# A change to a kernel

A Trainium2 kernel in raw Bass. Each change is traced through the code before it is run; then its result is given, and at the end why.

## The inputs

From the reference program:

~~~python
D_MODEL = 1024
BATCH = 1
SEQ = 512
DEPTH = 2
GRID_W = 64
CTX_LEN = 256
EPS = 1e-6
POOL_WINDOWS = (2, 4, 8, 16)
POOL_GROUPS = len(POOL_WINDOWS)
POOL_GROUP_DIM = D_MODEL // 8
POOL_WIDTH = POOL_GROUPS * POOL_GROUP_DIM
SGU_HEADS = 4
SGU_HEAD_DIM = D_MODEL // 8
SGU_WIDTH = SGU_HEADS * SGU_HEAD_DIM
CHUNK = 128
AB_IN = 2 * POOL_WIDTH + 3 * SGU_WIDTH
AB_MIX = POOL_WIDTH + SGU_WIDTH
FNET_HEADS = 4
FNET_HEAD_DIM = D_MODEL // 8
FNET_WIDTH = FNET_HEADS * FNET_HEAD_DIM
MLA_HEADS = 8
QK_NOPE = 64
QK_ROPE = 32
V_DIM = 64
Q_LORA = D_MODEL // 4
KV_LORA = D_MODEL // 8
MLA_WIDTH = MLA_HEADS * V_DIM
CD_IN = 2 * FNET_WIDTH + Q_LORA + KV_LORA + QK_ROPE + MLA_WIDTH
CD_MIX = FNET_WIDTH + MLA_WIDTH
ROPE_AXIS = QK_ROPE // 2
ROPE_BASE = 10000.0
Q_BLOCK = 128
ALPHA = (2 * DEPTH) ** 0.25
BETA = (8 * DEPTH) ** -0.25
N_EVEN = (DEPTH + 1) // 2
N_ODD = DEPTH // 2
CHUNK_2 = 64
HEAD_DIM = 64
N_HEADS_TOTAL = D_MODEL // HEAD_DIM
N_HEADS_B = N_HEADS_TOTAL // 4
def setup_inputs(seed=0):
    out = dict(first_inputs(seed))
    for name, value in second_inputs(seed + 1).items():
        if name != "x":
            out[name + "_2"] = value
    return out
def setup_inputs(seed=0):
    import zlib
    import numpy as np
    out = dict(_drawn_inputs(seed))
    spreads = {}
    factors = {'ctx': 8.0,
     'c_ctx': 5.279,
     'ab_b_mod': 8.0,
     'ab_pool_scale': 8.0,
     'ab_sgu_b': 8.0,
     'cd_b_mod': 8.0,
     'cd_q_norm': 8.0,
     'cd_kv_norm': 8.0,
     'cd_w_q_up': 6.632,
     'diff_lambda_k1_2': 8.0,
     'rel_bias_2': 2.681}
    for name, (base, spread) in spreads.items():
        noise = np.random.default_rng([zlib.crc32(name.encode()), seed]).standard_normal(out[name].shape)
        drawn = base * np.exp(spread * noise) if base else spread * noise
        out[name] = __import__('jax').numpy.asarray(drawn.astype(out[name].dtype))
    for name, factor in factors.items():
        out[name] = (out[name] * factor).astype(out[name].dtype)
    return out
~~~

## The kernel

This version passes the check below. Parts that the changes do not touch are left out, as marked.

~~~python
from contextlib import ExitStack
import math
import numpy as np
import concourse.bass as bass
from concourse import mybir
F32 = mybir.dt.float32
F32R = mybir.dt.float32r
ACT = mybir.ActivationFunctionType
ALU = mybir.AluOpType
AX = mybir.AxisListType
P = 128
D = 1024
KT = D // P
# ... lines 14 to 17 left out
NC = LC // P
# ... lines 19 to 49 left out
class Signal:
    def __init__(self, sem, step=1):
        self.sem, self.step, self.count, self.values = sem, step, 0, {}
    def mark(self, event):
        self.count += self.step
        self.values[event] = self.count
        return self.sem, self.step
    def __getitem__(self, event):
        return self.sem, self.values.get(event, 1)
# ... lines 59 to 77 left out
def weight_plan():
    plan, number = [], {}
    def add(key, *what):
        number[key] = len(plan)
        plan.append(what)
    for ch in range(10):
        add(("ab_in", ch), "ab_w_in", 0, "cols", ch * CW, CW, True)
        if ch > 5:
            w, c0 = LATE_MOD[6 + ch]
            add(("mod", 14 + ch), w, 0, "cols", c0, CW, False)
    for part in ("ab_x", "ab_c"):
        for c in range(4):
            add((part, c), "ab_w_out", 0, "rows", 256 * c, 2, True)
    for ch, (c0, n) in enumerate(CD_CHUNKS):
        add(("cd_in", ch), "cd_w_in", 0, "cols", c0, n, True)
    for c in range(2):
        add(("fnet", c), "cd_fnet_w", 0, "fnet", 256 * c, 256, True)
    for c in range(4):
        add(("cd", c), "cd_w_out", 0, "rows", 256 * c, 2, True)
    for layer in range(DEPTH):
        for f in (1, 2):
            if f == 2:
                for c, (_, pieces) in enumerate(MIX_CHUNKS):
                    add(("mix_in", layer, c), "w_in_2", layer, "pieces", pieces, CW, True)
                for c in range(4):
                    add((("mix", layer), c), "w_out_2", layer, "rows", 256 * c, 2, True)
            for c in range(FF // CW):
                add(("gate", f, layer, c), f"ffn{f}_w_gate_2", layer, "cols", c * CW, CW, True)
                add(("up", f, layer, c), f"ffn{f}_w_up_2", layer, "cols", c * CW, CW, True)
            for c in (*range(FT // 2 - 3), FT // 2 - 2, FT // 2 - 1, FT // 2 - 3):
                add((("ffn", f, layer), c), f"ffn{f}_w_down_2", layer, "rows", 256 * c, 2, True)
    return plan, number
def mix_order():
    order, free, made = [], {"pe": 0.0, "act": 0.0, "dve": 0.0, "pool": 0.0}, {}
    def due(needs):
        return max([made.get(n, 1e9) for n in needs], default=0.0)
# ... lines 114 to 212 left out
    while product or any(heads) or any(streams):
# ... lines 214 to 217 left out
        if ready:
            _, _, what, n = min(ready, key=lambda c: c[1])
# ... lines 220 to 238 left out
def build(nc, A, out):
# ... lines 240 to 244 left out
    with ctx:
        signals = []
        def signal(name, step=1):
            signals.append(Signal(ctx.enter_context(nc.semaphore(name)), step))
            return signals[-1]
        vecs_landed, ident_landed = signal("vectors_landed", 16), signal("ident_landed", 16)
        x_landed, ctx_landed = signal("x_landed", 16), signal("ctx_landed", 16)
        raw_landed = [signal(f"raw_landed_{i}", 16) for i in range(2)]
        mod_landed = [signal(f"mod_w_landed_{i}", 16) for i in range(6)]
        late_landed = [signal(f"late_mod_landed_{i}", 16) for i in range(2)]
        pool_w_landed, sgu_w_landed, sgu_b_landed = (signal(f"{n}_landed", 16) for n in ("pool_w", "sgu_w", "sgu_b"))
        pre_g_landed = signal("pre_g_landed", 16)
        count_landed, post_g_landed = signal("inv_count_landed", 16), signal("post_g_landed", 16)
        g_row_landed, b_row_landed = signal("g_row_landed", 16), signal("b_row_landed", 16)
        dft_d_landed, dft_l_landed, mla_landed = (signal(f"{n}_landed", 16) for n in ("dft_d", "dft_l", "mla"))
        band_landed, stick_landed = signal("band_bias_landed", 16), signal("stick_consts_landed", 16)
        lam_landed, dist_landed = signal("lambda_consts_landed", 16), signal("distances_landed", 16)
        stored = signal("stored", 16)
        psum_full = signal("psum_full")
        w_hi_made, silu_c_made, mod_row_made = signal("w_hi_made"), signal("silu_c_made"), signal("mod_row_made")
        scaled_act, h_hi_made, ab_kept = signal("scaled_by_act"), signal("h_hi_made"), signal("ab_kept")
        gb_silu, gate_row_made, normed = signal("gb_silu_made"), signal("gate_row_made"), signal("normed")
        cd_kept, squared, f_cs_made = signal("cd_kept"), signal("squared"), signal("f_cs_made")
        v_made, k_made, q_made, keys_shared = (signal(n) for n in ("v_made", "k_made", "q_made", "keys_shared"))
        exp_made, probs_turned = signal("exp_made"), signal("probs_turned_by_act")
# ... lines 270 to 275 stand in the diff
        sgu_w_turned, diag_made, v_stats = signal("sgu_w_turned"), signal("gate_diag_made"), signal("v_stats_made")
        v_normed, u_gated_made, mixed = signal("v_normed"), signal("u_gated_made"), signal("mixed")
        biased, residual, kept_dve = signal("variance_biased"), signal("residual_step"), signal("latent_kept_by_dve")
        rope_step, maxed, turned_dve = signal("rope_step"), signal("row_max_made"), signal("probs_turned_by_dve")
        summed, gated, ff_lo_made = signal("reciprocal_made"), signal("up_gated"), signal("ff_lo_made")
        stick_dve = signal("stick_step_dve")
        attn_put, lam_made, weighed = signal("attention_put"), signal("lambda_made"), signal("maps_weighed")
        biased_in, ob_step = signal("scores_biased"), signal("subln_step")
        pool_biased = signal("mean_biased_by_pool")
        consts_set, zeroed, pooled = signal("consts_set"), signal("pool_in_zeroed"), signal("pooled")
        rsqrt_made, ln_made, masked, stick_cut = (signal(n) for n in ("rsqrt_made", "ln_made", "band_masked", "stick_masked"))
# ... lines 287 to 290 left out
        def full(event, n=BANK, off=0):
            return bank(bank_of.get(event, 0), n, off)
        def rows(event, p0, p1, n=BANK, off=0):
            b = bank_of.get(event, 0)
# ... lines 295 to 297 left out
        X = sb(ctx, "X", [P, NT, D])
        main_hi = sb(ctx, "h_hi", [P, KT, L], F32R)
        main_lo = sb(ctx, "h_lo", [P, KT, L], F32R)
# ... lines 301 to 310 left out
        ctx_hi, ctx_lo = sb(ctx_parts, "ctx_hi", [P, KT, LC], F32R), sb(ctx_parts, "ctx_lo", [P, KT, LC], F32R)
# ... lines 312 to 316 left out
        silu_c = sb(first, "silu_c", [P, KT, 32])
# ... lines 318 to 320 left out
        scale1 = sb(first, "one_plus_scale", [P, KT, 2])
# ... lines 322 to 326 left out
        mod_w = [sb(mod_scope, "mod_w", [P, KT, CW]) for _ in range(6)]
# ... lines 328 to 338 left out
        late_w = [t[:, 0:n, :].rearrange("p a b -> p (a b)")[:, 0:KT * CW].rearrange("p (k n) -> p k n", n=CW)
# ... lines 340 to 342 left out
        ab_g, ab_b = sb(ab_tail, "g_row", [P, D]), sb(ab_tail, "b_row", [P, D])
        scale_odd = sb(ab_tail, "one_plus_scale_odd", [P, KT, 2])
        ab_tail.close()
        ctx_scope.close()
        cd = ExitStack()
# ... lines 348 to 376 left out
        cd_g, cd_b = sb(cd_tail, "g_row", [P, D]), sb(cd_tail, "b_row", [P, D])
# ... lines 378 to 427 left out
        def shape_of(c):
            _, _, kind, _, n, _ = PLAN[c]
            return (2, D) if kind == "rows" else (4 if kind == "fnet" else KT, n)
        slot_of, slot_before, last_in, turns = {}, {}, {}, 0
        for key, c in CHUNK.items():
            if PLAN[c][5]:
                spare = key[1] - (FT // 2 if key[0][0] == "ffn" else 4) + 2 if key[0] == "cd" or key[0][0] in ("mix", "ffn") else -1
                slot_of[key] = 2 + spare if spare >= 0 else turns % 2
                turns += spare < 0
                slot_before[key] = last_in.get(slot_of[key])
                last_in[slot_of[key]] = key
        def weights(key):
            nk, n = shape_of(CHUNK[key])
            return [t[:, 0:nk * n].rearrange("p (k n) -> p k n", k=nk) for t in split_tiles(key)]
        def split_tiles(key):
            i = slot_of[key]
            if i < 2:
                return w_split[i]
            if key[0] == "cd":
                return cd_spare[i - 2]
            if key[0][0] == "mix":
                return mix_spare[i - 2]
            return [t[:, 4 * i - 8:4 * i - 4, :].rearrange("p k n -> p (k n)") for t in (ff_hi, ff_lo)]
        def stat(kind, i, a, b):
            t, width, base, n = {"rms": (stats, 3, 0, 4), "turn": (stats, 3, 12, 4), "v": (stats_first, 9, 0, 24),
                                 "ln": (stats_first, 16, 0, 10), "latent": (stats_first, 2, 160, 10), "mla": (stats_first, 4, 180, 16),
                                 "band": (stats_mix, 3, 0, 24), "diff": (stats_mix, 7, 72, 16), "ob": (stats_mix, 8, 184, 4)}[kind]
            return t[:, base + width * (i % n) + a:base + width * (i % n) + b]
        def mods(n):
            return (mod_ab, "ab_b_mod", n) if n < 12 else (mod_cd, "cd_b_mod", n - 12)
        work_order = [("xt", t, h) for t in range(NT + NC) for h in range(2)]
        work_order += [("gate", s, h) for s in range(2) for h in range(2)]
# ... lines 460 to 469 left out
        work_number = {event: i for i, event in enumerate(work_order)}
# ... lines 471 to 491 left out
        def sync_program(sp):
            loaded = [0]
            def raws_to(end):
                while loaded[0] < min(end + 1, len(PLAN)):
# ... lines 496 to 505 left out
                    if c > 1:
                        before = key_of[c - 2]
                        if before[0] == "mod":
                            sp.wait_ge(*psum_full["modp", before[1]])
                        else:
                            sp.wait_ge(*w_lo_made[before])
# ... lines 512 to 528 left out
            sp.dma_start(X[:, :, :], A["x"][0].rearrange("(t p) d -> p t d", p=P)).then_inc(*x_landed.mark("all"))
# ... lines 530 to 559 left out
            sp.dma_start(ab_g[:, :], A["ab_ln_g"][0].partition_broadcast(P)).then_inc(*g_row_landed.mark("ab"))
            sp.dma_start(ab_b[:, :], A["ab_ln_b"][0].partition_broadcast(P)).then_inc(*b_row_landed.mark("ab"))
# ... lines 562 to 572 left out
            sp.dma_start(cd_g[:, :], A["cd_ln_g"][0].partition_broadcast(P)).then_inc(*g_row_landed.mark("cd"))
            sp.dma_start(cd_b[:, :], A["cd_ln_b"][0].partition_broadcast(P)).then_inc(*b_row_landed.mark("cd"))
# ... lines 575 to 583 left out
            before = None
            for layer in range(DEPTH):
                for s in (("ffn", 1, layer), ("mix", layer), ("ffn", 2, layer)):
                    begin = CHUNK["mix_in", layer, 0] if s[0] == "mix" else CHUNK["gate", s[1], layer, 0]
                    if s[0] == "ffn":
                        raws_to(begin + 4)
                        sp.wait_ge(*residual["scaled", before or "cd", NT - 1])
                        gains(s, layer)
                    if s[0] == "mix":
                        raws_to(begin + 3)
                        sp.wait_ge(*psum_full["y", before, NT - 1])
# ... lines 595 to 598 left out
                        sp.wait_ge(*residual["normed", before, NT - 1])
# ... lines 600 to 607 left out
                    before = s
            raws_to(len(PLAN))
            for t in range(NT):
                sp.wait_ge(*residual["x", before, t])
                sp.dma_start(out[0, t * P:(t + 1) * P, :], X[:, t, :]).then_inc(*stored.mark("all"))
            sp.wait_ge(*stored["all"])
        def tensor_program(pe):
            holder = {}
            rot = Ring(range(8))
            def claim(b, event):
                if b in holder:
                    pe.wait_ge(*freed.get(holder[b], (psum_full.sem, 1)))
# ... lines 620 to 630 left out
            def begin(key):
                pe.wait_ge(*w_lo_made[key])
# ... lines 633 to 673 left out
            def rms_turn(s, t):
                for h in range(2):
                    b = claim(2 * t + h, ("rt", s, t, h))
                    if h == 0:
                        pe.wait_ge(*residual["scaled", s, t])
# ... lines 679 to 694 left out
            def down(s, nk, hi, lo, ready, follow):
                chunks = nk // 2
                last = [chunks - TAIL + c for c in range(TAIL)]
                for c in range(chunks - TAIL):
                    begin((s, c))
                    for i in range(NT):
                        m = down_part(s, nk, hi, lo, c, i, i * P, ready, c == 0)
                    done(m, ("chunk", s, c))
                    end((s, c))
                for i in range(NT):
                    order = last if i or chunks == TAIL else [last[0], last[2], last[3], last[1]]
                    for n, c in enumerate(order):
                        if i == 0:
                            pe.wait_ge(*w_lo_made[s, c])
                        m = down_part(s, nk, hi, lo, c, i, i * P, ready, chunks == TAIL and n == 0)
                        if n == TAIL - 1:
                            done(m, ("y", s, i))
                        elif i == NT - 1:
                            done(m, ("tail", s, c))
                        if i == NT - 1:
                            end((s, c))
                    if i and follow:
                        follow(i - 1)
                rot.at = 0
# ... lines 719 to 839 left out
            def x_follow(i):
                pe.wait_ge(*ln_made["ab_x", i])
                turn("xo", i, X[:, i, :], (2 * i, 2 * i + 1))
            def c_follow(i):
                pe.wait_ge(*ln_made["ab_c", i])
# ... lines 845 to 1009 left out
            def mixing(layer, before):
# ... lines 1011 to 1031 left out
                for step in MIX_ORDER:
# ... lines 1033 to 1038 left out
                    elif kind == "project":
# ... lines 1040 to 1042 left out
                        for k in range(4 * half_, 4 * half_ + 4):
                            m = mm3(bank(b), w[0][:, k, j * P:(j + 1) * P], w[1][:, k, j * P:(j + 1) * P], h_hi[0][:, k, :], h_lo[0][:, k, :],
                                    k == 0, k == KT - 1)
# ... lines 1046 to 1136 left out
                    elif kind == "out":
# ... lines 1138 to 1142 left out
                        m = down_part(s, KT, h_hi, h_lo, c, t, t * P, out_ready, c == 0)
# ... lines 1144 to 1152 left out
            before = "cd"
            for layer in range(DEPTH):
                ffn(1, layer, before, True)
                mixing(layer, ("ffn", 1, layer))
                ffn(2, layer, ("mix", layer), layer + 1 < DEPTH)
                before = ("ffn", 2, layer)
        def scalar_program(act):
            def spare_free(key):
                s = key[0]
# ... lines 1162 to 1165 left out
                else:
                    act.wait_ge(*psum_full["chunk", s, 2 * (slot_of[key] - 2) + 1])
            def split_hi(key):
                c = CHUNK[key]
                nk, n = shape_of(c)
                act.wait_ge(*raw_landed[c % 2][c])
                if slot_of[key] < 2 and slot_before[key]:
                    act.wait_ge(*psum_full["used", slot_before[key]])
                elif slot_of[key] > 1:
                    spare_free(key)
                act.activation(split_tiles(key)[0][:, 0:nk * n], raw[c % 2][:, 0:nk * n], ACT.Copy).then_inc(*w_hi_made.mark(key))
# ... lines 1177 to 1206 left out
                wv = work_tile(event)[:, :].rearrange("p (k n) -> p k n", k=4)
                act.wait_ge(*part_made["sum", event])
                act.activation(tokens(hi, slice(4, 8), off, P), wv, ACT.Copy).then_inc(*h_hi_made.mark(event))
            def split_hi_of(event, o, src, ready):
                act.wait_ge(*ready)
                act.activation(o, src, ACT.Copy).then_inc(*h_hi_made.mark(event))
            def gate_copy(event, s, h):
                copy(gate_rows[:, s, h * BANK:(h + 1) * BANK], event, full(event), gate_row_made)
            def normalize(s, t, tile):
                act.wait_ge(*residual["ln_bias", s, t])
# ... lines 1217 to 1223 stand in the diff
                               accum_out=stat("turn", t, 0, 1)).then_inc(*squared.mark(("turn", s, t)))
            def turn_hi(s, t):
                for h in range(2):
                    event = ("rt", s, t, h)
                    act.wait_ge(*psum_full[event])
                    act.activation(main_hi[:, 4 * h:4 * h + 4, t * P:(t + 1) * P], full(event).rearrange("p (k n) -> p k n", k=4),
                                   ACT.Copy).then_inc(*h_hi_made.mark(event))
            def residual_square(s, t):
                event = ("y", s, t)
                if t:
                    act.wait_ge(*residual["x", s, t - 1])
# ... lines 1235 to 1237 left out
            def down(s, nk, sink, more=True):
                first_chunk, chunks = CHUNK[s, 0], nk // 2
                for c in range(chunks - TAIL):
                    if c:
                        split_at(first_chunk + c + 1)
                for n in range(1, TAIL):
                    split_at(first_chunk + chunks - TAIL + n)
                for i in range(NT):
                    if i == NT - 1:
                        split_at(first_chunk + chunks)
                        split_at(first_chunk + chunks + 1)
                    if s != "cd":
                        sink(i)
                    if more and i:
                        turn_hi(s, i - 1)
                    if s == "cd":
                        sink(i)
                    if more and i < NT - 1:
                        turn_square(s, i)
# ... lines 1257 to 1326 left out
            down_first("ab_x", KT, NT, lambda i: normalize("ab_x", i, X[:, i, :]), x_follow)
            down_first("ab_c", KT, NC, lambda i: normalize("ab_c", i, CTX[:, i, :]), between=lambda c: x_follow(2 + c))
# ... lines 1329 to 1395 left out
            for n in range(len(seq) + 2):
                if n < len(seq):
# ... lines 1398 to 1401 left out
                    b = bank_of.get(("scores", hd, t, 0), 0)
                    act.activation(probs[n % 2][:, :], psum[:, b * BANK:b * BANK + LA], ACT.Exp, bias=stat("mla", n, 1, 2), scale=SC,
                                   accum_out=stat("mla", n, 2, 3)).then_inc(*exp_made.mark(("mla", hd, t)))
                    for r in range(2):
                        freed["scores", hd, t, r] = exp_made["mla", hd, t]
                if 0 <= n - 1 < len(seq):
                    event = ("pturn", *seq[n - 1], 0)
                    if n > 2:
                        act.wait_ge(*psum_full["pv", *seq[n - 3]])
                    copy(probsT[(n - 1) % 2][:, 0:BANK], event, full(event), probs_turned, ("mla", *seq[n - 1]))
                if n < len(seq) and seq[n][0] + 1 < HEADS and seq[n][1] in beside:
                    beside[seq[n][1]](seq[n][0] + 1)
# ... lines 1414 to 1420 stand in the diff
                        sink(half_)
                        if half_ == 0 and n == 0:
                            turn_square(before, 3)
                        if half_ == 0 and n == 1:
                            turn_hi(before, 3)
                        if half_ == 1 and n == 1:
                            split_at(split_after)
            def ffn(f, layer, before, more):
                s = ("ffn", f, layer)
                used = []
                def gate(k, half_, n):
                    event, u = ("gate", s, k, half_), len(used)
                    used.append((k, half_))
                    if u > 2:
                        act.wait_ge(*ff_lo_made["up", s, *used[u - 3]])
                    copy(work[u % 3][:, 0:n], event, full(event, n), silu_made, func=ACT.Silu)
                def up(k, half_, off, n):
                    event = ("up", s, k, half_)
                    act.wait_ge(*gated[event])
                    act.activation(ff_hi[:, k, off:off + n], work[used.index((k, half_)) % 3][:, 0:n], ACT.Copy).then_inc(*ff_hi_made.mark(event))
                sinks = [lambda half_, j=j: gate(j, half_, LC) for j in range(2)]
                sinks += [lambda half_, j=j: up(j, half_, *HALVES[half_]) for j in range(2)]
                first_groups(before, sinks, CHUNK["gate", f, layer, 1])
                for c in range(1, FF // CW):
                    split_at(CHUNK["up", f, layer, c])
                    for j in range(2):
                        gate(2 * c + j, 0, L)
                    split_at(CHUNK["up", f, layer, c] + 1)
# ... lines 1449 to 1451 left out
                down(s, FT, lambda i: residual_square(s, i), more)
            def mixing(layer, before):
# ... lines 1454 to 1459 left out
                first_groups(before, sinks, CHUNK["mix_in", layer, 2])
# ... lines 1461 to 1557 left out
        def vector_program(dve):
            def split_lo(key):
                c = CHUNK[key]
                nk, n = shape_of(c)
                hi, lo = split_tiles(key)
                dve.wait_ge(*w_hi_made[key])
                dve.tensor_tensor(lo[:, 0:nk * n], raw[c % 2][:, 0:nk * n], hi[:, 0:nk * n].bitcast(F32),
                                  ALU.subtract).then_inc(*w_lo_made.mark(key))
# ... lines 1566 to 1568 left out
            def split_lo_of(event, o, src, hi):
                dve.wait_ge(*h_hi_made[event])
                dve.tensor_tensor(o, src, hi.bitcast(F32), ALU.subtract).then_inc(*h_lo_made.mark(event))
            def bias_variance(event, a, scale, weight=1.0):
                dve.tensor_scalar(a, a, scale / weight ** 2, EPS / weight ** 2, ALU.mult, ALU.add).then_inc(*biased.mark(event))
            dve.memset(silu_c[:, :, :], 0.0).then_inc(*silu_zeroed.mark("all"))
            dve.wait_ge(*ident_landed["all"])
            dve.tensor_tensor(mod_sum[:, :], ident[:, 0:2], ident[:, 32:34], ALU.add).then_inc(*mod_sum_made.mark("first"))
            dve.wait_ge(*mod_sum_made["first"])
            dve.tensor_tensor(mod_sum[:, :], mod_sum[:, :], ident[:, 64:66], ALU.add).then_inc(*mod_sum_made.mark("all"))
# ... lines 1579 to 1581 left out
            def mod_turn(n):
# ... lines 1583 to 1587 left out
                dve.tensor_tensor(dst[:, 2 * ch:2 * ch + 2, :], full(event, 4).rearrange("p (j s) -> p j s", s=2),
                                  col(name, 2 * ch, 2).unsqueeze(2).broadcast_to([P, 2, 2]), ALU.add).then_inc(*mod_made.mark(n))
                freed[event] = mod_made[n]
            def turn(kind, t, hi, lo, off, scale, shift):
# ... lines 1592 to 1595 left out
                dve.tensor_tensor(wv, full(event).rearrange("p (k n) -> p k n", k=4),
                                  scale[:, 4:8].unsqueeze(2).broadcast_to([P, 4, P]), ALU.mult).then_inc(*part_made.mark(event))
                freed[event] = part_made[event]
                dve.wait_ge(*part_made[event])
                dve.tensor_tensor(wv, wv, shift[:, 4:8].unsqueeze(2).broadcast_to([P, 4, P]), ALU.add).then_inc(*part_made.mark(("sum", event)))
# ... lines 1601 to 1605 left out
            def gate_diags(event, mod, h, s):
                dve.wait_ge(*work_free(event))
                for j in range(4):
                    m = dve.tensor_scalar(work_tile(event)[:, j * P:(j + 1) * P], ident[:, :], mod[:, 16 + 4 * h + j, s:s + 1], None, ALU.mult)
                m.then_inc(*diag_made.mark(event))
            def layer_norm(s, t, tile, grow, g_row):
                event, y = ("y", s, t), psum[:, 2 * t * BANK:(2 * t + 2) * BANK]
                if s == "cd" and t == 0:
                    dve.wait_ge(*gate_row_made["gate_cd", 1])
                elif t == 0:
                    dve.wait_ge(*gate_row_made["gate", 1, 1])
                dve.wait_ge(*psum_full[event])
                i = {"ab_x": 0, "ab_c": 4, "cd": 6}[s] + t
                for h in range(2):
                    w, sl = work_tile(("lnw", s, t, h)), slice(h * BANK, (h + 1) * BANK)
                    dve.wait_ge(*work_free(("lnw", s, t, h)))
                    dve.tensor_tensor(w[:, :], y[:, sl], grow[:, sl], ALU.mult).then_inc(*residual.mark(("gated", s, t, h)))
                    freed["y", s, t, h] = residual["gated", s, t, h]
                    dve.wait_ge(*residual["gated", s, t, h])
                    dve.scalar_tensor_tensor(out=tile[:, sl], in0=tile[:, sl], scalar=ALPHA, in1=w[:, :], op0=ALU.mult,
                                             op1=ALU.add).then_inc(*residual.mark(("lnw", s, t, h)))
                dve.wait_ge(*residual["lnw", s, t, 1])
                for h in range(2):
                    m = dve.bn_stats(stat("ln", i, 6 * h, 6 * h + 6), tile[:, h * BANK:(h + 1) * BANK])
                m.then_inc(*residual.mark(("stats", s, t)))
                dve.wait_ge(*residual["stats", s, t])
# ... lines 1632 to 1637 stand in the diff
                dve.wait_ge(*normed[s, t])
                if t == 0:
                    dve.wait_ge(*g_row_landed[s[0:2]])
                dve.tensor_tensor(tile, tile, g_row[:, :], ALU.mult).then_inc(*residual.mark(("gain", s, t)))
            def turn_scale(s, t):
                if t == 0:
                    dve.wait_ge(*pre_g_landed[s])
                dve.wait_ge(*rsqrt_made["turn", s, t])
                dve.scalar_tensor_tensor(out=wide[1][:, :], in0=X[:, t, :], scalar=stat("turn", t, 2, 3), in1=pre_g[:, :], op0=ALU.mult,
                                         op1=ALU.mult).then_inc(*residual.mark(("scaled", s, t)))
# ... lines 1648 to 1653 left out
            def residual_add(s, t):
# ... lines 1655 to 1657 left out
                dve.wait_ge(*rsqrt_made[event])
                dve.scalar_tensor_tensor(out=w[:, :], in0=y, scalar=stat("rms", t, 2, 3), in1=post_g[:, :], op0=ALU.mult,
                                         op1=ALU.mult).then_inc(*residual.mark(("normed", s, t)))
                for h in range(2):
                    freed["y", s, t, h] = residual["normed", s, t]
                dve.wait_ge(*residual["normed", s, t])
                dve.tensor_tensor(X[:, t, :], X[:, t, :], w[:, :], ALU.add).then_inc(*residual.mark(("x", s, t)))
            def down(s, nk, sink, more=True):
                first_chunk, chunks = CHUNK[s, 0], nk // 2
                for c in range(chunks - TAIL):
                    if c:
                        split_at(first_chunk + c + 1)
                for n in range(1, TAIL):
                    split_at(first_chunk + chunks - TAIL + n)
                for i in range(NT):
                    if more and i:
                        turn_lo(s, i - 1)
                    sink(i)
                    if more and i < NT - 1:
                        turn_scale(s, i)
                    if i == NT - 2:
                        split_at(first_chunk + chunks)
                        split_at(first_chunk + chunks + 1)
# ... lines 1681 to 1698 left out
            dve.tensor_scalar(scale1[:, :, :], mod_ab[:, 8:16, :], 1.0, None, ALU.add).then_inc(*scale_made.mark("ab"))
# ... lines 1700 to 1704 left out
            for ch in range(10):
# ... lines 1706 to 1718 left out
                if ch in (6, 7):
                    for t in range(6):
                        event = ("v", ch, t)
                        dve.wait_ge(*psum_full[event])
                        for j in range(2):
# ... lines 1724 to 1730 left out
                            dve.wait_ge(*rsqrt_made[event, j])
                            hd = 2 * (ch - 6) + j
                            dve.tensor_scalar(v_norm[:, t, hd * P:(hd + 1) * P], ps, stat("v", i, 6, 7), stat("v", i, 8, 9),
                                              ALU.subtract, ALU.mult).then_inc(*v_normed.mark((ch, t, j)))
# ... lines 1735 to 1738 left out
                for j in range(2):
                    g = 2 * (ch % 2) + j
                    n = 8 + 2 * ch + j
                    for r, (off, width) in enumerate(RANGES):
# ... lines 1743 to 1748 left out
                        if ch > 7:
                            event = ("gb", ch, j, r)
                            dve.wait_ge(*gb_silu["ab", ch, j, r])
                            dve.tensor_tensor(u_gated[:, g, off:off + width], u_gated[:, g, off:off + width], work_tile(event)[:, 0:width],
                                              ALU.mult).then_inc(*u_gated_made.mark(event))
# ... lines 1754 to 1759 left out
            for g in range(4):
                for r, (off, n) in enumerate(RANGES):
# ... lines 1762 to 1765 left out
                    dve.scalar_tensor_tensor(out=w, in0=full(event, n), scalar=col("ab_pool_scale", g), in1=silu_ga[:, g, off:off + n],
                                             op0=ALU.mult, op1=ALU.mult).then_inc(*part_made.mark(event))
# ... lines 1768 to 1770 left out
            for hd in range(4):
                for r, (off, n) in enumerate(RANGES):
# ... lines 1773 to 1776 left out
                    dve.tensor_tensor(w, full(event, n), u_gated[:, hd, off:off + n], ALU.mult).then_inc(*part_made.mark(event))
# ... lines 1778 to 1781 left out
            dve.tensor_scalar(scale_odd[:, :, :], mod_cd[:, 8:16, :], 1.0, None, ALU.add).then_inc(*scale_made.mark("cd"))
# ... lines 1783 to 1787 left out
            down_first("ab_x", KT, NT, lambda i: layer_norm("ab_x", i, X[:, i, :], gate_rows[:, 0, :], ab_g), x_follow)
            down_first("ab_c", KT, NC, lambda i: layer_norm("ab_c", i, CTX[:, i, :], gate_rows[:, 1, :], ab_g), between=lambda c: x_follow(2 + c))
            for c in range(NC):
                turn("ct", c, h_hi, h_lo, L + c * P, scale_odd[:, :, 1], mod_cd[:, 0:8, 1])
            def rms_latent(event, i, w, ps, scale):
                dve.wait_ge(*squared[event])
                bias_variance(event, stat("latent", i, 0, 1), scale)
                dve.wait_ge(*rsqrt_made[event])
                return dve.tensor_scalar(w, ps, stat("latent", i, 1, 2), None, ALU.mult)
# ... lines 1797 to 1802 left out
            def turn_q(t):
                event = ("qt", t)
                dve.wait_ge(*psum_full[event])
                for k in range(2):
                    m = dve.tensor_scalar(cqT[:, k, t * P:(t + 1) * P], full(event, P, k * P), col("cd_q_norm", k), None, ALU.mult)
                m.then_inc(*kept_dve.mark(event))
                freed[event] = kept_dve[event]
            def turn_kv(t):
                event = ("kvt", t)
                dve.wait_ge(*psum_full[event])
                dve.tensor_scalar(ckvT[:, t * P:(t + 1) * P], full(event, P), col("cd_kv_norm", 0), None, ALU.mult)
                dve.tensor_copy(krT[0:QK, t * P:(t + 1) * P], rows(event, 0, QK, P, P)).then_inc(*kept_dve.mark(("kvT", t)))
                freed[event] = kept_dve["kvT", t]
            for ch in range(8):
                if ch == 1:
                    dve.wait_ge(*ln_made["ab_x", NT - 1])
# ... lines 1819 to 1838 left out
            def rope(event, tile):
# ... lines 1840 to 1842 left out
                dve.tensor_tensor(w[0:QK, :], rows(event, 0, QK), rope_s[:, :], ALU.mult).then_inc(*rope_step.mark(("sin", event)))
                freed[event] = rope_step["sin", event]
                dve.tensor_tensor(tile, tile, rope_c[:, :], ALU.mult).then_inc(*rope_step.mark(("cos", event)))
                dve.wait_ge(*rope_step["cos", event])
                dve.tensor_tensor(tile, tile, w[0:QK, :], ALU.add).then_inc(*rope_step.mark(event))
# ... lines 1848 to 1853 left out
            for c in range(2):
                split_at(CHUNK["fnet", c] + 1)
                for j in range(2):
# ... lines 1857 to 1860 left out
                    dve.tensor_tensor(work_tile(event)[:, :], full(event), silu_fg[:, g, :], ALU.mult).then_inc(*part_made.mark(event))
# ... lines 1862 to 1867 left out
            for n in range(len(seq) + 2):
                if n < len(seq):
# ... lines 1870 to 1872 left out
                    dve.tensor_reduce(stat("mla", n, 0, 1), psum[:, b * BANK:b * BANK + LA], AX.X, ALU.max).then_inc(*maxed.mark(("raw", event)))
                    dve.wait_ge(*maxed["raw", event])
                    dve.tensor_scalar(stat("mla", n, 1, 2), stat("mla", n, 0, 1), -SC, None, ALU.mult).then_inc(*maxed.mark(("mla", *seq[n])))
# ... lines 1876 to 1884 left out
                if 0 <= n - 2 < len(seq):
# ... lines 1886 to 1889 left out
                    dve.tensor_scalar(o_mla[:, t, hd * 64:(hd + 1) * 64], full(event, 64), stat("mla", n - 2, 3, 4), None,
                                      ALU.mult).then_inc(*attn_put.mark(("mla", hd, t)))
# ... lines 1892 to 1894 left out
            for t in range(NT):
# ... lines 1896 to 1899 left out
                dve.tensor_tensor(wv, full(event).rearrange("p (k n) -> p k n", k=4), silu_dg[:, :, t * P:(t + 1) * P],
                                  ALU.mult).then_inc(*part_made.mark(event))
# ... lines 1902 to 1913 left out
            def ffn(f, layer, before, more):
                s = ("ffn", f, layer)
                used = []
                def up(k, half_, off, n):
# ... lines 1918 to 1921 left out
                    dve.tensor_tensor(w, w, full(event, n), ALU.mult).then_inc(*gated.mark(event))
                    freed[event] = gated[event]
                    dve.wait_ge(*ff_hi_made[event])
                    dve.tensor_tensor(ff_lo[:, k, off:off + n], w, ff_hi[:, k, off:off + n].bitcast(F32), ALU.subtract).then_inc(*ff_lo_made.mark(event))
# ... lines 1926 to 1934 left out
            def mixing(layer, before):
                s = ("mix", layer)
                lam_init = 0.8 - 0.6 * math.exp(-0.3 * layer)
                first_groups(before, [lambda half_: None] * 4, CHUNK["mix_in", layer, 2])
                def lambda_sums():
                    dve.wait_ge(*lam_landed[layer])
                    for i in range(2):
                        dve.tensor_tensor(lam[:, 2 * i, :], lam[:, 2 * i, :], lam[:, 2 * i + 1, :], ALU.mult).then_inc(*lam_made.mark((s, i)))
                        dve.wait_ge(*lam_made[s, i])
                        dve.tensor_reduce(lam_s[:, i:i + 1], lam[:, 2 * i, :], AX.X, ALU.add).then_inc(*lam_made.mark(("sums", s)))
                def minus_lambda():
                    dve.wait_ge(*lam_exp[s])
                    dve.tensor_tensor(lam_s[:, 4:5], lam_s[:, 2:3], lam_s[:, 3:4], ALU.subtract).then_inc(*lam_made.mark(("difference", s)))
                    dve.wait_ge(*lam_made["difference", s])
                    dve.tensor_scalar(lam_s[:, 5:6], lam_s[:, 4:5], -1.0, -lam_init, ALU.mult, ALU.add).then_inc(*lam_made.mark(s))
                    dve.tensor_scalar(sub_g[:, :], sub_g[:, :], 1.0 - lam_init, None, ALU.mult).then_inc(*ob_step.mark(("gain", s)))
                for step in MIX_ORDER:
# ... lines 1952 to 1960 left out
                    elif kind == "band_scores":
# ... lines 1962 to 1973 left out
                        m = dve.tensor_tensor(w[:, width - near:width], full(event, near, width - near), band_bias[:, h, 256 - near:256], ALU.add)
                        if width > near:
                            m = dve.tensor_scalar(w[:, 0:width - near], full(event, width - near), far[:, h:h + 1], None, ALU.add)
# ... lines 1977 to 1979 left out
                        dve.tensor_reduce(stat("band", i, 0, 1), w, AX.X, ALU.max, negate=True).then_inc(*maxed.mark(("a", s, i)))
                    elif kind == "band_values":
# ... lines 1982 to 1987 left out
                        dve.tensor_scalar(o_tok[:, t, h * 64:(h + 1) * 64], full(event, 64), stat("band", i, 2, 3), None,
                                          ALU.mult).then_inc(*attn_put.mark(("a", s, i)))
                        freed[event] = attn_put["a", s, i]
                    elif kind == "diff_scores":
# ... lines 1992 to 1994 left out
                        for mp in range(2):
# ... lines 1996 to 2004 left out
                            dve.scalar_tensor_tensor(out=w, in0=dist[:, L - width:L], scalar=slope, in1=full(event, width), op0=ALU.mult,
                                                     op1=ALU.add).then_inc(*biased_in.mark(event))
                            freed[event] = biased_in[event]
                            dve.wait_ge(*biased_in[event])
                            dve.tensor_reduce(stat("diff", i, mp, mp + 1), w, AX.X, ALU.max, negate=True).then_inc(*maxed.mark(("b", s, i, mp)))
                    elif kind == "diff_weights":
# ... lines 2011 to 2019 left out
                        dve.scalar_tensor_tensor(out=stat("diff", i, 5, 6), in0=stat("diff", i, 4, 5), scalar=lam_s[:, 5:6], in1=stat("diff", i, 2, 3),
                                                 op0=ALU.mult, op1=ALU.mult).then_inc(*weighed.mark(("lambda", s, i)))
                        dve.wait_ge(*weighed["lambda", s, i])
                        dve.scalar_tensor_tensor(out=w0, in0=w1, scalar=stat("diff", i, 5, 6), in1=w0, op0=ALU.mult,
                                                 op1=ALU.add).then_inc(*weighed.mark(("sum", s, i)))
                    elif kind == "stick_abs":
# ... lines 2026 to 2028 left out
                        dve.scalar_tensor_tensor(out=soft[:, :], in0=z[:, :], scalar=-1.0, in1=z[:, :], op0=ALU.mult,
                                                 op1=ALU.min).then_inc(*stick_dve.mark(("abs", s, h)))
                    elif kind == "stick_mask":
# ... lines 2032 to 2034 left out
                        dve.scalar_tensor_tensor(out=soft[:, :], in0=z[:, :], scalar=0.0, in1=soft[:, :], op0=ALU.max,
                                                 op1=ALU.add).then_inc(*stick_dve.mark(("softplus", s, h)))
                    elif kind == "stick_sums":
# ... lines 2038 to 2043 left out
                        dve.tensor_tensor(z[:, o:o + width], z[:, o:o + width], full(event, width), ALU.subtract).then_inc(*stick_dve.mark(("sums", s, h, kt)))
                        freed[event] = stick_dve["sums", s, h, kt]
                    elif kind == "assemble_norm":
# ... lines 2047 to 2054 left out
                        dve.tensor_tensor(squares, ob, ob, ALU.mult).then_inc(*ob_step.mark(("square", s, t)))
                        dve.wait_ge(*ob_step["square", s, t])
                        dve.tensor_reduce(stat("ob", t, 0, 4), squares.rearrange("p (h c) -> p h c", h=4), AX.X,
                                          ALU.add).then_inc(*ob_step.mark(("squares", s, t)))
                        dve.wait_ge(*ob_step["squares", s, t])
                        bias_variance(("ob", s, t), stat("ob", t, 0, 4), 1.0 / 64)
                    elif kind == "assemble_turn":
                        t = step[1]
                        ov = o_tok[:, t, 384:640].rearrange("p (h c) -> p h c", h=4)
                        dve.wait_ge(*rsqrt_made["ob", s, t])
                        dve.tensor_tensor(ov, ov, stat("ob", t, 4, 8).unsqueeze(2).broadcast_to([P, 4, 64]), ALU.mult).then_inc(*ob_step.mark(("normed", s, t)))
                        dve.wait_ge(*ob_step["normed", s, t])
                        dve.tensor_tensor(ov, ov, sub_g[:, :].unsqueeze(1).broadcast_to([P, 4, 64]), ALU.mult).then_inc(*ob_step.mark(("done", s, t)))
# ... lines 2068 to 2089 left out
        def gpsimd_program(pool):
            def rsqrt(event, o, a, n):
                pool.wait_ge(*biased[event])
                pool.tensor_tensor(o, a, half[:, 0:n], ALU.pow).then_inc(*rsqrt_made.mark(event))
# ... lines 2094 to 2098 left out
            for g, window in enumerate(POOL_WINDOWS):
# ... lines 2100 to 2104 left out
                while span < window:
                    width -= span
                    dst = sums[:, side, :]
                    pool.tensor_tensor(dst[:, 0:width], src[:, 0:width], src[:, span:span + width], ALU.add).then_inc(*pooled.mark(("sum", g, span)))
                    pool.wait_ge(*pooled["sum", g, span])
                    src, side, span = dst, 1 - side, 2 * span
                for r, (off, n) in enumerate(RANGES):
                    o, a = PAD_OFF[r] - window // 2, pooled_in[:, g, PAD_OFF[r]:PAD_OFF[r] + n]
                    pool.tensor_tensor(src[:, o:o + n], src[:, o:o + n], inv_cnt[:, off:off + n], ALU.mult).then_inc(*pooled.mark(("mean", g, r)))
                    pool.wait_ge(*pooled["mean", g, r])
                    pool.tensor_tensor(a, src[:, o:o + n], a, ALU.subtract).then_inc(*pooled.mark(g))
            for ch in (6, 7):
                for t in range(6):
# ... lines 2118 to 2126 stand in the diff
                pool.tensor_tensor(tile, tile, b_row[:, :], ALU.add).then_inc(*ln_made.mark((s, t)))
            for t in range(NT):
                layer_norm("ab_x", t, X[:, t, :], ab_b)
            for t in range(NC):
                layer_norm("ab_c", t, CTX[:, t, :], ab_b)
            for kind, n in (("q", NT), ("kv", 6)):
                for t in range(n):
                    i = t + NT * (kind == "kv")
                    rsqrt((kind, t), stat("latent", i, 1, 2), stat("latent", i, 0, 1), 1)
            def mean_rsqrt(event, kind, t, weight=1.0):
                pool.wait_ge(*squared[event])
                pool.tensor_scalar(stat(kind, t, 1, 2), stat(kind, t, 0, 1), 1.0 / weight ** 2, EPS / weight ** 2, ALU.mult,
                                   ALU.add).then_inc(*pool_biased.mark(event))
                pool.wait_ge(*pool_biased[event])
                pool.tensor_tensor(stat(kind, t, 2, 3), stat(kind, t, 1, 2), half[:, 0:1], ALU.pow).then_inc(*rsqrt_made.mark(event))
# ... lines 2142 to 2148 stand in the diff
                    if s[0] == "ffn":
                        before = ("mix", layer) if s[1] == 2 else ("cd" if layer == 0 else ("ffn", 2, layer - 1))
                    mean_rsqrt(("turn", before, 3), "turn", 3)
                    if s[0] == "mix":
                        pool.wait_ge(*band_landed[layer])
                        pool.memset(band_bias[0:64, :, 192:256], NEG).then_inc(*masked.mark(s))
                        for step in MIX_ORDER:
                            if step[0] == "stick_mask":
                                h = step[1]
# ... lines 2158 to 2161 left out
                                for kt in range(NT):
                                    o = STARTS[kt]
                                    pool.tensor_tensor(soft[:, o:o + P], soft[:, o:o + P], strict[:, 0, :], ALU.mult)
                                    pool.tensor_tensor(z[:, o:o + P], z[:, o:o + P], strict[:, 1, :], ALU.add).then_inc(*stick_cut.mark((s, h)))
# ... lines 2166 to 2240 left out
~~~

## The check

Each version is built for the chip and then run in the instruction-level simulator with its race detector on. The run must end, and the outputs must be finite and agree with the reference within bounds. A version can fail by a data race, a semaphore race, a deadlock, NaN or inf, wrong values, a read of memory that it has not written, or a refusal by the build. The simulator fills memory that was never written with NaN and refuses most reads of bytes that still belong to an earlier tile.

## Change 1, to the kernel above

~~~diff
--- before.py
+++ after.py
@@ -270,6 +270,7 @@
         silu_made, ff_hi_made, mix_kept = signal("silu_made"), signal("ff_hi_made"), signal("mix_kept")
         lam_exp, stick_copied, stick_step = signal("lambda_exp_made"), signal("stick_copied"), signal("stick_step_act")
         attn_kept = signal("attention_kept_by_act")
+        ln_put = signal("ln_put")
         mod_sum_made, silu_zeroed = signal("mod_sum_made"), signal("silu_zeroed")
         cols_made, mod_made, w_lo_made = signal("cols_made"), signal("mod_made"), signal("w_lo_made")
         scale_made, part_made, h_lo_made = signal("one_plus_scale_made"), signal("scaled_by_dve"), signal("h_lo_made")
@@ -1217,7 +1218,7 @@
                 i = {"ab_x": 0, "ab_c": 4, "cd": 6}[s] + t
                 act.activation(tile, tile, ACT.Identity, scale=stat("ln", i, 14, 15), bias=stat("ln", i, 15, 16)).then_inc(*normed.mark((s, t)))
             def turn_square(s, t):
-                act.wait_ge(*(ln_made["cd", t] if s == "cd" else residual["x", s, t]))
+                act.wait_ge(*(ln_put[t] if s == "cd" else residual["x", s, t]))
                 if t:
                     act.wait_ge(*psum_full["rt", s, t - 1, 1])
                 act.activation(wide[1][:, :], X[:, t, :], ACT.Square, scale=D ** -0.5,
@@ -1414,7 +1415,7 @@
             for t in range(NT):
                 event = ("attn", t)
                 split_hi_of(event, main_hi[:, 4:8, t * P:(t + 1) * P], work_tile(event)[:, :].rearrange("p (k n) -> p k n", k=4), part_made[event])
-            down("cd", KT, lambda i: normalize("cd", i, X[:, i, :]))
+            down("cd", KT, lambda i: None)
             def first_groups(before, sinks, split_after):
                 for half_ in range(2):
                     for n, sink in enumerate(sinks):
@@ -1632,6 +1633,17 @@
                 dve.bn_aggr(stat("ln", i, 12, 14), stat("ln", i, 0, 12)).then_inc(*residual.mark(("aggr", s, t)))
                 dve.wait_ge(*residual["aggr", s, t])
                 bias_variance(("ln", s, t), stat("ln", i, 13, 14), 1.0)
+                if s == "cd":
+                    if t == 0:
+                        dve.wait_ge(*g_row_landed[s])
+                        dve.wait_ge(*b_row_landed[s])
+                    dve.scalar_tensor_tensor(out=tile, in0=tile, scalar=stat("ln", i, 12, 13), in1=g_row[:, :], op0=ALU.subtract,
+                                             op1=ALU.mult).then_inc(*residual.mark(("gain", s, t)))
+                    dve.wait_ge(*residual["gain", s, t])
+                    dve.wait_ge(*rsqrt_made["ln", s, t])
+                    dve.scalar_tensor_tensor(out=tile, in0=tile, scalar=stat("ln", i, 14, 15), in1=cd_b[:, :], op0=ALU.mult,
+                                             op1=ALU.add).then_inc(*ln_put.mark(t))
+                    return
                 dve.wait_ge(*rsqrt_made["ln", s, t])
                 dve.scalar_tensor_tensor(out=stat("ln", i, 15, 16), in0=stat("ln", i, 12, 13), scalar=-1.0, in1=stat("ln", i, 14, 15),
                                          op0=ALU.mult, op1=ALU.mult).then_inc(*residual.mark(("ln_bias", s, t)))
@@ -2118,9 +2130,11 @@
                     for j in range(2):
                         i = 12 * (ch - 6) + 2 * t + j
                         rsqrt((("v", ch, t), j), stat("v", i, 8, 9), stat("v", i, 7, 8), 1)
-            def layer_norm(s, t, tile, b_row):
+            def deviation(s, t):
                 i = {"ab_x": 0, "ab_c": 4, "cd": 6}[s] + t
                 rsqrt(("ln", s, t), stat("ln", i, 14, 15), stat("ln", i, 13, 14), 1)
+            def layer_norm(s, t, tile, b_row):
+                deviation(s, t)
                 if t == 0:
                     pool.wait_ge(*b_row_landed[s[0:2]])
                 pool.wait_ge(*residual["gain", s, t])
@@ -2142,7 +2156,7 @@
             for t in range(NT):
                 if t:
                     mean_rsqrt(("turn", "cd", t - 1), "turn", t - 1)
-                layer_norm("cd", t, X[:, t, :], cd_b)
+                deviation("cd", t)
             for layer in range(DEPTH):
                 for s in (("ffn", 1, layer), ("mix", layer), ("ffn", 2, layer)):
                     before = {"mix": ("ffn", 1, layer)}.get(s[0])
~~~

### Trace

1. Hunks in order.
 - A semaphore `ln_put` with step 1 is added.
 - Scalar `turn_square` waits on `ln_put[t]` instead of `ln_made["cd", t]` when `s == "cd"`.
 - The scalar `down("cd", ...)` sink becomes `lambda i: None`, removing four in-place activations on `X[:, i, :]` and the `normed` increments for cd.
 - Vector `layer_norm` gains a cd branch: two `scalar_tensor_tensor` on `tile`, reading `stat("ln", i, 12..15)`, `g_row` and `cd_b`, then `return`.
 - Gpsimd splits out `deviation`; `layer_norm` calls it.
 - The gpsimd cd loop calls only `deviation("cd", t)`, so the add of `cd_b` and `ln_made["cd", t]` go.

2. Arithmetic. For cd, `i = 6 + t`, giving slots 6 to 9 of 10. `bn_aggr` writes mean in column 12 and variance in 13. `bias_variance` turns 13 into var + EPS. `deviation` writes column 14 with `half[:, 0:n], ALU.pow`, the same reciprocal deviation the old path used as scale. The first new instruction gives (x - mean)·g, the second multiplies by column 14 and adds b. The old path gave (x·r - mean·r)·g + b. The two are equal up to rounding. Column 15 is not written for cd, and its only printed reader is `normalize`, no longer called for cd.

3. Operand rules. Both instructions have two SBUF tensor inputs of [128, 1024] fp32 and a [P, 1] fp32 pointer scalar. The tiles span all 128 partitions, so the inputs start in the same quadrant. The Trainium skill's hang concerns two SBUF inputs starting in different quadrants, which does not arise. `out` and `in0` name the same addresses element for element, and a two-tensor op does not split one tensor over both read ports. `cd_b` is bound in `build` at the `cd_tail` line before the vector program is defined.

4. Are `tile` and the mean settled before the first new instruction? The half writes are covered by the wait on `residual["lnw", s, t, 1]`, the later count on one queue. The `bn_stats` reads are covered by `residual["stats", s, t]`, and column 12 by `residual["aggr", s, t]`. `bias_variance` may still be running, but touches only column 13. The next write of `tile` follows `dve.wait_ge(*residual["gain", s, t])`, which fences the same-engine read after write. Column 14 is fenced by `rsqrt_made["ln", s, t]`. No gap appears among these neighbours.

5. Row vectors. At t = 0 vector waits for `g_row_landed["cd"]` and `b_row_landed["cd"]`. Each semaphore carries the "ab" transfer first and "cd" second, so the cd value is 32, the full total of both transfers. An early partial count cannot meet it. For t = 1, 2, 3 the same queue is already past the wait. The earlier pool wait for "ab" at 16 is unchanged. The lines by which sync reaches the cd transfers are left out; the transfers are adjacent, and both were already needed by cd tile 0.

6. Removed waits, scalar side. `normalize("cd", ...)` waited on `residual["ln_bias", ...]`; its write to X goes with it. The remaining scalar read is in `turn_square`, which waits for `ln_put[t]`, values 1, 2, 3, 4 for t = 0 to 3. Only vector increments that semaphore, in queue order, each increment on the completing second instruction. X is therefore final before squaring.

7. Does `ln_put[t]` cover what `ln_made["cd", t]` used to imply about `wide[1]` and earlier pool work? The vector instruction carrying it runs after `rsqrt_made["ln", "cd", t]`, which pool gives after its earlier work in the printed order. Vector's own earlier work was already behind the old chain through `gain`. For t > 0 the wait on `psum_full["rt", s, t - 1, 1]` remains, so the previous `wide[1]` contents were consumed by the transposes. The ordering is carried over.

8. Removed waits, pool side. Pool no longer waits for `residual["gain", "cd", t]` or b_row cd, but no longer touches X or `cd_b` either. Its next work is `mean_rsqrt(("turn", "cd", t), ...)`, fenced by `squared`, which follows `ln_put[t]`. After t = 3 comes `mean_rsqrt(("turn", before, 3), ...)` with `before == "cd"`, and only later mixing work behind `band_landed`. Pool is thus behind the final normalization there too.

9. Deadlock, first trip. Vector finishes `bias_variance` for cd 0 and waits for `rsqrt_made`. Pool at t = 0 runs `deviation("cd", 0)`, needing only `biased`. Vector then raises `ln_put` to 1. Scalar, with an empty sink, is in `turn_square("cd", 0)` and raises `squared`. Pool at t = 1 runs `mean_rsqrt` for turn 0 before `deviation("cd", 1)`. That releases `turn_scale("cd", 0)` on vector, printed before its `sink(1)`. The orders match.

10. Middle trip, i = 2. Scalar does `turn_hi(1)`, then `turn_square(2)` on `ln_put` ≥ 3. Vector does `turn_lo(1)`, `layer_norm` 2, `turn_scale(2)`, then two splits. Pool does turn 1, then deviation 2. Scalar reaches its matching splits at the start of i = 3, after `turn_square(2)`, so vector's `split_lo` has its `w_hi_made`. No circle forms.

11. Last trip, i = 3. Vector does `turn_lo(2)` and raises `ln_put` to 4. Pool does turn 2, then `deviation("cd", 3)`. Scalar finishes `turn_hi(2)` and reaches `turn_square(before, 3)` in `first_groups`, whose wait of 4 is met; pool then handles turn 3.

12. Later reuse of `cd_b` and `stats_first`. Vector is now the last reader. Sync's printed gate for the first ffn gains is `residual["scaled", "cd", NT - 1]`, which follows `rsqrt_made` turn 3, `squared` and `ln_put[3]`. That covers the reader. Other allocations over the freed cd scope stand in left-out lines.

13. Stale names. If something still waited for `ln_made["cd", t]`, `values.get(event, 1)` would give 1, met too soon. The one printed user is changed by the diff. Sync, tensor and vector code printed for this phase uses `residual["scaled", ...]`, `rsqrt_made["turn", ...]` and `psum_full`. `normed["cd", t]` has its only printed reader after the new `return`. PSUM release is untouched: `freed["y", s, t, h]` is set before the branch.

14. Semaphore and space budget: one more semaphore, and no new buffer. The ab calls of `layer_norm` on vector and pool keep their old bodies, pool's being `deviation` followed by the former lines.

15. Weighing. The riskiest new access is the second in-place vector instruction, reading pool-written column 14 and the just-written tile; it is closed by `dve.wait_ge(*residual["gain", s, t])` and `dve.wait_ge(*rsqrt_made["ln", s, t])`. Its consumer is closed by `ln_put[t]`. The remaining doubt is an unseen reader of `ln_made["cd", ...]` or an unseen overlay. The forecast is that the version passes.

Verdict before the run: it passes the check (chance of passing: 90 in 100).

### Result

The version failed with a data race.

~~~text
RaceCondition: Single-core race (core 0)
WRITE(work_14) without proper synchronization with prior op WRITE(work_14) which is DVE instruction #626, but this WRITE is only synchronized with DVE instructions through #622.
Prior Instruction I-20065 : DVE TensorTensor wait:S[residual_step]>=60 out=[dt.float32@work_14_set:[[512, 128], [1, 512]]] in=[dt.float32@psum_set+3072:[[4096, 128], [1, 512]], dt.float32@gate_rows_31_set:[[2048, 128], [1, 512]]] op=AluOpType.mult  update:S[residual_step]++1
Current Instruction I-16689 : ACT Activation wait:S[psum_full]>=361 out=[dt.float32@work_14_set:[[512, 128], [1, 256]]] in=[dt.float32@psum_set:[[4096, 128], [1, 256]], 0, 1, 0] func=ActivationFunctionType.Silu  update:S[silu_made]++1
~~~

## Trying a fix

The prior write, DVE #626, reads PSUM at column 3072: y of tile 3, half 0. It is the `gated` product of `layer_norm("cd", 3, ...)`, put into a work tile. The current write is ACT's first `gate(0, 0, LC)`, 256 wide, into `work[0]`. For u = 0 it waits only for `psum_full`. `first_groups` calls this sink before `turn_square(before, 3)`, so `ln_put` 4 comes too late; `ln_put` 3 and the PE's split wait lie before #626. Formerly `normalize("cd", 3)` waited for `ln_bias` beforehand. The line that set the fault off is `down("cd", KT, lambda i: None)`. ACT needs DVE's last read of its lnw work tiles, `residual["lnw", "cd", 3, 1]`. The emptied sink is the place, since it precedes every gate; u = 1 and 2 already follow `ln_put` 4.

~~~diff
--- before.py
+++ after.py
@@ -1416,5 +1416,5 @@
                 event = ("attn", t)
                 split_hi_of(event, main_hi[:, 4:8, t * P:(t + 1) * P], work_tile(event)[:, :].rearrange("p (k n) -> p k n", k=4), part_made[event])
-            down("cd", KT, lambda i: None)
+            down("cd", KT, lambda i: act.wait_ge(*residual["lnw", "cd", i, 1]))
             def first_groups(before, sinks, split_after):
                 for half_ in range(2):
~~~

The count for `residual["lnw", "cd", 3, 1]` comes after the writes and reads of both lnw work tiles on vector's queue, so the first gate can overwrite either. Each new wait stands where `normalize` waited for a later event of the same tile, so it adds no circle, and only vector raises that semaphore. No semaphore or buffer is added. The remaining risk is another ordering in a left-out line that the old scalar or pool waits supplied. Chance of passing: 90 in 100.

The patched version passed the check.

The run confirms that the wait removes the race and leaves no fault that the check finds; the patched version was not run on a chip. The patch cures the fault and keeps the whole change. The waits for tiles 0 to 2 are redundant, since `ln_put[i]` follows at once. It gives up any overlap of the first gate with tile 3's lnw steps. The same wait could stand in `gate` for `u == 0`.

## Why change 1 failed

A scratch tile may be overwritten only once the other engine's last use of it is known to be over. `gate` waits for a reader only when `u > 2`, and `psum_full` for the first `LC` tokens does not imply that the last cd tile is done. `normalize` had supplied that order as a side effect of its wait for `ln_bias`. The body of `work_tile` is left out; that `("lnw", "cd", 3, 0)` lies in `work[0]` is read from the message. The Trainium skill says engines synchronize only through semaphores, so a chip could mix the Silu result with the gated product (not run).

The trace in hindsight. Step 11 went wrong: "reaches `turn_square(before, 3)` in `first_groups`, whose wait of 4 is met". It skipped what scalar does first, the call of `sink(half_)`.

Steps 6 and 7 assumed that the removed wait guarded only X and `wide[1]`. Step 6 named `residual["ln_bias", ...]` but did not ask which later scalar writes leaned on that wait. Step 7's "The ordering is carried over" is false between the end of `down("cd", ...)` and `turn_square("cd", 3)`.

Following `work` would have shown it: `layer_norm` uses `work_tile(("lnw", s, t, h))`, and the first gate writes `work[0]` with no reuse wait. Step 15 therefore named the wrong access as riskiest. Steps 2, 9 and 10 hold.

To carry over. When an engine's block is removed together with its wait, list every later access of that engine up to the replacement wait. Check for each, shared scratch tiles included, whether the removed wait was its only order against another engine.
